# A change to a kernel

A Trainium2 kernel in raw Bass. Each change is traced through the code before it is run; then its result is given, and at the end why.

## The inputs

From the reference program:

~~~python
D_MODEL = 1024
BATCH = 1
SEQ = 1024
DEPTH = 1
HEAD_DIM = 64
MIX_WIDTH = D_MODEL
NSA_HEADS = (MIX_WIDTH // 2) // HEAD_DIM
NSA_KV_GROUPS = 2
NSA_GROUP_SIZE = NSA_HEADS // NSA_KV_GROUPS
NSA_WIDTH = NSA_HEADS * HEAD_DIM
NSA_KV_WIDTH = NSA_KV_GROUPS * HEAD_DIM
CMP_BLOCK = 32
CMP_STRIDE = 16
CMP_HIDDEN = 256
SEL_BLOCK = 64
SEL_TOPK = 16
SEL_FORCE = 1e4
WINDOW = 512
Q_BLOCK = 128
RWKV_HEADS = (MIX_WIDTH - NSA_WIDTH) // HEAD_DIM
RWKV_WIDTH = RWKV_HEADS * HEAD_DIM
DECAY_LORA = 64
AAA_LORA = 64
GATE_LORA = 128
RWKV_GN_EPS = 64e-5
D_FF = 2816
MEM_TOKENS = 256
MEM_HEADS = 4
MEM_HEAD_DIM = D_MODEL // MEM_HEADS
ROPE_THETA = 10000.0
NORM_EPS = 1e-6
NEG_INF = -1e30
NSA_SPLITS = (NSA_WIDTH,) + (NSA_KV_WIDTH,) * 6 + (3 * NSA_HEADS,)
RWKV_SPLITS = (RWKV_WIDTH,) * 3 + (DECAY_LORA, AAA_LORA, GATE_LORA)
NSA_COLS = sum(NSA_SPLITS)
RWKV_COLS = sum(RWKV_SPLITS)
IN_COLS = NSA_COLS + RWKV_COLS
kernel_name = 'hybrid_nsa_rwkv7_macaron_block'
~~~

The reference program's inputs, by name, type and shape:

~~~text
x: float32 [1, 1024, 1024]
mem: float32 [1, 256, 1024]
ffn1_pre_g: float32 [1, 1024]
ffn1_w_gate: float32 [1, 1024, 2816]
ffn1_w_up: float32 [1, 1024, 2816]
ffn1_w_down: float32 [1, 2816, 1024]
ffn1_post_g: float32 [1, 1024]
mix_pre_g: float32 [1, 1024]
w_in: float32 [1, 1024, 3096]
cmp_pe_k: float32 [1, 32, 64]
cmp_w1_k: float32 [1, 2048, 256]
cmp_w2_k: float32 [1, 256, 64]
cmp_pe_v: float32 [1, 32, 64]
cmp_w1_v: float32 [1, 2048, 256]
cmp_w2_v: float32 [1, 256, 64]
nsa_out_g: float32 [1, 512]
rwkv_mu: float32 [1, 1792]
rwkv_w0: float32 [1, 512]
rwkv_w2: float32 [1, 64, 512]
rwkv_a0: float32 [1, 512]
rwkv_a2: float32 [1, 64, 512]
rwkv_g2: float32 [1, 128, 512]
rwkv_k_k: float32 [1, 512]
rwkv_k_a: float32 [1, 512]
rwkv_r_k: float32 [1, 512]
rwkv_gn_g: float32 [1, 512]
rwkv_gn_b: float32 [1, 512]
w_out: float32 [1, 1024, 1024]
mix_post_g: float32 [1, 1024]
mem_pre_g: float32 [1, 1024]
mem_kv_g: float32 [1, 1024]
mem_wq: float32 [1, 1024, 1024]
mem_wk: float32 [1, 1024, 1024]
mem_wv: float32 [1, 1024, 1024]
mem_wo: float32 [1, 1024, 1024]
mem_post_g: float32 [1, 1024]
ffn2_pre_g: float32 [1, 1024]
ffn2_w_gate: float32 [1, 1024, 2816]
ffn2_w_up: float32 [1, 1024, 2816]
ffn2_w_down: float32 [1, 2816, 1024]
ffn2_post_g: float32 [1, 1024]
~~~

## The kernel

This version passes the check below. Parts that the changes do not touch are left out, as marked.

~~~python
from contextlib import ExitStack, contextmanager, nullcontext
import numpy as np
import concourse.bass as bass
from concourse import mybir
P = 128
F32 = mybir.dt.float32
F32R = mybir.dt.float32r
ALU = mybir.AluOpType
ACT = mybir.ActivationFunctionType
AX_X = mybir.AxisListType.X
D = 1024
T = 1024
KD = D // P
TT = T // P
HALF = 512
# ... lines 16 to 21 left out
    def sem(self, name):
        self.taken.append(self.nc.alloc_semaphore(name=name))
        return self.taken[-1]
# ... lines 25 to 59 left out
        self.taken = []
def sbuf(nc, ctx, name, shape, dt=F32):
# ... lines 62 to 69 stand in the diff
    PAIRS = F // (2 * P)
    LAST = PAIRS - 1
    before, after = first_gain is not None, next_gain is not None
# ... lines 73 to 76 left out
    with core.stage() as ctx:
        begun = raw is not None
# ... lines 79 to 85 stand in the diff
            work = sbuf(nc, ctx, f"{tag}_work", [P, 4, D])
        if junk is None:
            junk = sbuf(nc, ctx, f"{tag}_junk", [P, D], mybir.dt.bfloat16)
        stats = sbuf(nc, ctx, f"{tag}_stats", [P, 3, 3, TT])
        ps = psum(nc, ctx, f"{tag}_ps", [P, 8, HALF])
        def quarter(t, k, h):
            return t[:, 4 * k:4 * k + 4, h * HALF:(h + 1) * HALF]
        b11, b12, b21, b22 = ([quarter(t, k, h) for t in (hi, lo)] for k in range(2) for h in range(2))
        t1, t2, t3 = ([t_hi[n][:], t_lo[n][:]] for n in range(3))
        t4 = b12
        moving = (b11, b21, t2, t3, t4, t1, b22)
        x_first, xn_first, g_first = y[:, 0:4, :], y[:, 4:6, :], work[:, 0, :]
        r0, r1, r2 = (y[:, 2 * n:2 * n + 2, :].rearrange("p a (b n) -> p (a b) n", n=HALF) for n in range(3))
# ... lines 99 to 129 left out
        added = core.sems(f"{tag}_added", 4)
# ... lines 131 to 135 left out
        def of_norm(name):
            return [core.sem(f"{tag}_{name}{n}") for n in range(3)]
# ... lines 138 to 143 stand in the diff
        a_dram = kept_dram.rearrange("(c p) n -> p c n", p=P)
        def split_at(i, s):
            return i * 7 + (s - 2)
# ... lines 147 to 160 left out
        def banks(s):
            return ps[:, BANKS[s]:BANKS[s] + 2, :]
        def down_bank(m):
            return ps[:, 2 + m % 4, :]
        def part(m):
            return slice(None), m // 2, slice(m % 2 * HALF, (m % 2 + 1) * HALF)
        def x_of(t):
            return raw[:].rearrange("p n (a k) f -> p (n a) (k f)", a=2)[:, t % 4, :]
        def turn_bank(n, t, h):
            bank = (4, 5, 6, 7) if n == 0 else (0, 1, 6, 7)
# ... lines 171 to 176 stand in the diff
                if t >= 4:
                    sp.wait_ge(normed[0], t - 3)
                sp.dma_start(x_first[:, t % 4, :], x_in[of_tile(t), :]).then_inc(first_in[t % 4], 16)
            def load_pair(i):
                for n in range(2):
                    sp.dma_start(raw[:, n], gu_dram[n][:, :, bass.ds(i * 2 * P, 2 * P)]).then_inc(raw_in, 16)
            def keep_first(j, h):
                sp.wait_ge(first_prod[h], j + 1)
                sp.dma_start(kept_dram[j * P:(j + 1) * P, h * HALF:(h + 1) * HALF], c[:, 2 + h, 1, :]).then_inc(kept[2 + h], 16)
            def keep(i, e):
                j, h = (0, 1, 1, 0)[e], (0, 0, 1, 1)[e]
                sp.wait_ge(prod_done, silu_at(i, e))
                sp.dma_start(kept_dram[bass.ds(i * 2 * P + j * P, P), h * HALF:(h + 1) * HALF], c[:, e, 1, :]).then_inc(kept[e], 16)
# ... lines 190 to 195 left out
            if before:
                load_first(0)
                sp.dma_start(g_first, row(first_gain)).then_inc(first_gain_in, 16)
# ... lines 199 to 210 left out
            sp.wait_ge(split_lo, split_at(1, A22))
# ... lines 212 to 214 left out
            with sp.Fori(2, LAST) as i:
                keep(i - 1, C12)
                sp.wait_ge(split_lo, split_at(i, A22))
# ... lines 218 to 221 left out
            sp.wait_ge(split_lo, split_at(LAST, A22))
# ... lines 223 to 233 left out
            sp.wait_ge(down_lo, 4 * LAST - 2)
            load_d(LAST)
            sp.wait_ge(down_lo, 4 * LAST)
# ... lines 237 to 243 left out
            if after:
                sp.dma_start(g_next, row(next_gain)).then_inc(gains_in, 16)
# ... lines 246 to 258 left out
        def _(act):
            def first_hi(j):
                for k in range(2):
                    nc.scalar.copy(w_hi[:, 2 * j + k], w_of(j, k)).then_inc(split_hi, 1)
            def first_gate(j, h):
# ... lines 264 to 266 left out
                nc.scalar.activation(c[:, 2 + h, 0, :], ps[:, h, :], ACT.Silu).then_inc(first_silu[h], 1)
# ... lines 268 to 330 left out
            def rms(n, t, src, scale, at):
                if t:
                    act.wait_ge(summed[n], t)
                nc.scalar.activation(junk[:], src, ACT.Square, accum_out=stats[:, n, 0, t:t + 1]).then_inc(summed[n], 1)
# ... lines 335 to 377 left out
            pair(LAST, last=True)
            act.wait_ge(seven_mm, mm_at(LAST, S4))
# ... lines 380 to 383 left out
            with act.Fori(1, LAST // 2) as n:
                down_pair(n * 2, 0)
# ... lines 386 to 391 stand in the diff
                        act.wait_ge(added[m % 4], 4 * (LAST - 1) + m // 4 + 1)
                    rms(1, t, y[:, t, :], 4.0 / D, 2)
                t = step - 1
# ... lines 395 to 397 left out
                t = step - 3
# ... lines 399 to 401 left out
        def _(dve):
            def first_lo(j):
                for k in range(2):
                    dve.wait_ge(split_hi, 2 * j + k + 1)
                    nc.vector.tensor_tensor(w_lo[:, 2 * j + k], w_of(j, k), w_hi[:, 2 * j + k].bitcast(F32),
                                            ALU.subtract).then_inc(split_lo, 1)
            def first_product(j, h):
# ... lines 409 to 411 left out
                nc.vector.tensor_tensor(c[:, 2 + h, 1, :], ps[:, 2 + h, :], c[:, 2 + h, 0, :], ALU.mult).then_inc(first_prod[h], 1)
            def w_split(i, s):
                dve.wait_ge(split_hi, split_at(i, s))
                nc.vector.tensor_tensor(w_lo[:, SLOT[s]], operand(s), w_hi[:, SLOT[s]].bitcast(F32),
                                        ALU.subtract).then_inc(split_lo, 1)
            def w_sums(i):
                dve.wait_ge(raw_in, i * 32 + 32)
                nc.vector.tensor_tensor(s1, w_of(1, 0), w_of(1, 1), ALU.add).then_inc(summed_w, 1)
                dve.wait_ge(summed_w, i * 4 - 3)
                nc.vector.tensor_tensor(s2, s1, w_of(0, 0), ALU.subtract).then_inc(summed_w, 1)
                nc.vector.tensor_tensor(s3, w_of(0, 0), w_of(1, 0), ALU.subtract).then_inc(summed_w, 1)
                dve.wait_ge(summed_w, i * 4 - 2)
                nc.vector.tensor_tensor(s4, w_of(0, 1), s2, ALU.subtract).then_inc(summed_w, 1)
# ... lines 425 to 430 left out
            def x_split(n, t, src):
                dve.wait_ge(x_hi, n)
                nc.vector.tensor_tensor(t[1], src, t[0].bitcast(F32), ALU.subtract).then_inc(x_lo, 1)
# ... lines 434 to 484 left out
            def down_split(p, q, s):
# ... lines 486 to 489 left out
                nc.vector.tensor_tensor(l[q][at], src[:, n, :].rearrange("p (b n) -> p b n", b=2), h[q][at].bitcast(F32),
                                        ALU.subtract).then_inc(down_lo, 1)
            def add(p, m, first=False):
                dve.wait_ge(dn_mm[m % 4], p * 4 + (m // 4 + 1))
                if first:
# ... lines 495 to 497 left out
                    nc.vector.tensor_copy(y[part(m)], down_bank(m)).then_inc(added[m % 4], 1)
                else:
                    nc.vector.tensor_tensor(y[part(m)], down_bank(m), y[part(m)], ALU.add).then_inc(added[m % 4], 1)
# ... lines 501 to 518 left out
            def turned_lo(n, t):
                for h in range(2):
                    dve.wait_ge(hi_done[n], 2 * t + h + 1)
                    at = (slice(None), slice(4 * h, 4 * h + 4), of_tile(t))
                    nc.vector.tensor_tensor(lo[at], turn_bank(n, t, h), hi[at].bitcast(F32), ALU.subtract).then_inc(lo_done[n], 1)
# ... lines 524 to 543 left out
            if before:
# ... lines 545 to 547 left out
                dve.wait_ge(lo_done[0], 2 * TT)
# ... lines 549 to 561 left out
            with dve.Fori(2, LAST) as i:
                pair(i)
            pair(LAST, last=True)
            down_pair(0, 0, first=True)
            with dve.Fori(0, LAST // 2 - 1) as n:
                down_pair(n * 2 + 1, 1)
                down_pair(n * 2 + 2, 0)
# ... lines 569 to 574 stand in the diff
                    add(LAST - 1, 2 * t + 1)
                t = step - 1
# ... lines 577 to 596 left out
        def _(pe):
            def three(out, w, x, start, stop):
                (wh, wl), (xh, xl) = w, x
                nc.tensor.matmul(out, wh, xh, start=start, stop=False)
                nc.tensor.matmul(out, wh, xl, start=False, stop=False)
                return nc.tensor.matmul(out, wl, xh, start=False, stop=stop)
# ... lines 603 to 612 left out
            def seven(i, first=False):
                for s in range(7):
                    pe.wait_ge(split_lo, split_at(i, s))
# ... lines 616 to 635 left out
            def down(p, q, m, first=False, more=False, rest=False):
# ... lines 637 to 641 left out
                elif not first or m >= 4:
                    pe.wait_ge(added[m % 4], p * 4 + m // 4)
                elif m == 2:
                    pe.wait_ge(joined, joined_at(LAST, 4))
# ... lines 646 to 652 left out
            def turn(n, src, t):
                pe.wait_ge(normed[n], t + 1)
                if t >= 2:
                    pe.wait_ge(lo_done[n], 2 * (t - 1))
# ... lines 657 to 659 left out
            if before:
                for t in range(4):
                    turn(0, xn_first, t)
                pe.wait_ge(lo_done[0], 8)
# ... lines 664 to 668 left out
            if before:
                turn(0, xn_first, 6)
                turn(0, xn_first, 7)
                pe.wait_ge(lo_done[0], 2 * TT)
# ... lines 673 to 685 left out
            for m in range(4):
                down(LAST, 0, m, rest=True)
            for t in range(2, TT):
                if after and t >= 4:
                    turn(2, xn, t - 4)
                for m in (2 * t, 2 * t + 1):
                    down(LAST - 1, 1, m, more=True)
                    down(LAST, 0, m, rest=True)
# ... lines 694 to 699 stand in the diff
    eps = sbuf(nc, ctx, "eps", [P, 3])
    loaded, set_ = core.sem("ident_loaded"), core.sem("eps_set")
# ... lines 702 to 739 left out
CH = 64
NCH = T // CH
PAIRS = 4
RW = PAIRS * P
# ... lines 744 to 770 left out
def in_order(engine, takes, needs, lag=None, tiling=None):
    lag = lag or {}
    users = {e: [] for e in needs}
    for e, before in needs.items():
# ... lines 775 to 788 left out
    free, end, plan, now = dict.fromkeys(ready, 0.0), {}, [], None
# ... lines 790 to 797 left out
        free[eng] = at + takes[e]
# ... lines 799 to 810 left out
    def event(e, eng, us, *after):
        engine[e], takes[e], needs[e] = eng, us, [x for x in after if x]
# ... lines 813 to 888 left out
def attend_and_recur(core, tag, rot_hi, rot_lo, kc_hi_dram, kc_lo_dram, v_tok, vc_dram, gates,
# ... lines 890 to 896 left out
    with core.stage() as ctx:
# ... lines 898 to 935 left out
        ps = [psum(nc, ctx, f"{tag}_ps{j}", [P, 2, HALF]) for j in range(2)]
# ... lines 937 to 1248 left out
                def copy(dst, src):
                    nc.scalar.copy(dst, src).then_inc(by_act[j], 1)
# ... lines 1251 to 1379 left out
MIXED, PROJECTED, CHUNKS = 14, 25, 41
# ... lines 1381 to 1402 left out
def front_plan():
    engine, takes, needs, lag = {}, {}, {}, {}
    at = {kind: c for c, kind in enumerate(KINDS)}
    def event(e, eng, us, *after, late=HOP):
        engine[e], takes[e], needs[e], lag[e] = eng, us, [x for x in after if x], late
    def reader(use):
        return {"zw": ("sg", *use[1:]), "cum": ("dec", *use[1:]), "turn": ("tcopy", *use[1:]), "mturn": ("mlo", 0), "vturn": ("vcopy", *use[1:])}[use[0]]
    def room(use):
        n = WIDE_ORDER.index(use)
# ... lines 1412 to 1415 left out
    for c, (kind, p) in enumerate(KINDS):
        m = c - PROJECTED
# ... lines 1418 to 1426 stand in the diff
            if kind == "memk":
                event(("store_km", p), "sp", 0.2, ("evac", c), late=4.0)
            elif p == KD - 1:
                for t in range(2):
                    event(("vturn", t), "pe", 1.0, ("evac", c), room(("vturn", t)), ("mturn", 1))
# ... lines 1432 to 1438 stand in the diff
            room_for = {"k": ("res", p - 2), "r": ("store_ops", p - 2), "v": ("store_bonus", p - 2)}[kind]
        if c >= MIXED + 3:
            room_for = used(c - 3)
        event(("evac", c), "act", 2.4 if kind == "mixers" else 1.2, ("mm", c, 1), c and ("evac", c - 1), room_for,
              *([("norm", PAIRS - 1, 1), ("cum", PAIRS - 1, 1)] if c == MIXED + 2 else []))
        if c < MIXED:
            event(("mix", c), "dve", 1.35, ("evac", c), c and ("mix", c - 1))
    event(("tanh",), "act", 1.9, ("mix", 0))
# ... lines 1447 to 1490 left out
    for s in range(2):
# ... lines 1492 to 1497 left out
        event(("store_c", s), "sp", 0.3, ("cfin", s), late=3.0)
    event(("tables",), "sp", 0.3, ("res", 3), late=5.0)
    for n in range(6):
        event(("swap", n), "sp", 0.5, ("evac", at[("rot", n)]), *([("rot", n - 2)] if n >= 2 else [("store_ops", 3), ("bsum", 3, 1)]), late=4.0)
        event(("rot", n), "dve", 3.8, ("swap", n), ("tables",), n and ("rot", n - 1))
        event(("rhi", n), "act", 1.2, ("rot", n), n and ("rhi", n - 1), *([("store_rot", n - 2)] if n >= 2 else [("store_ops", 3), ("cum", 3, 1)]))
        event(("rlo", n), "dve", 1.3, ("rhi", n), *([("store_rot", n - 2)] if n >= 2 else [("bfin", 3), ("store_gate", 3)]))
# ... lines 1505 to 1511 stand in the diff
    at = {kind: c for c, kind in enumerate(KINDS)}
    DH, G, NB, HID, ST = 64, 2, 63, 256, 16
    NC = G * NB
    SMALL = 16 * 12
# ... lines 1516 to 1523 stand in the diff
        xr = sbuf(nc, ctx, f"{tag}_xr", [P, 3, T])
        vt = sbuf(nc, ctx, f"{tag}_vt", [P, 2, TT, P])
# ... lines 1526 to 1529 left out
        mu = sbuf(nc, ctx, f"{tag}_mu", [P, 2, MIXED])
# ... lines 1531 to 1535 left out
        c_w2s = sbuf(nc, ctx, f"{tag}_c_w2s", [P, 2, DH])
        c_hid = sbuf(nc, ctx, f"{tag}_c_hid", [P, 2, NC])
        c_tab = sbuf(nc, ctx, f"{tag}_c_tab", [DH, 2, NC])
# ... lines 1539 to 1546 stand in the diff
        cos, sin = dec[:, 0, :], dec[:, 1, :]
        w0 = xr[:, 2, 0:RW]
        tri, pairsum = xr[:, 2, RW + P:RW + 3 * P], xr[:, 2, RW + 3 * P:T]
        lora, glo = lg[:, 0, :], lg[:, 1, :]
        c_kv = krv[:, 0, 0:2, :]
        x_mem, g_mem, junk = krv[:, 1, 0:2, :], krv[:, 1, 2, :], dec[:, 2, :]
# ... lines 1553 to 1561 left out
        vec_step, hi_split, lo_split, multiplied, evacuated, mixed = (
# ... lines 1563 to 1582 left out
        def use_of(e):
            return WIDE_ORDER.index(e)
        def of_half(h):
# ... lines 1586 to 1591 stand in the diff
                return raw[:, slot]
            if slot < 4:
                return vt[:, slot - 2]
            return six[:, slot - 4, :].rearrange("p (k n) -> p k n", n=P)
        def home(c):
# ... lines 1597 to 1601 left out
            if kind in "krv":
                return krv[:, p % 2, "krv".index(kind), :]
# ... lines 1604 to 1607 left out
            return xr[:, (c - MIXED) % 3, :]
        @block.sync
        def _(sp):
# ... lines 1611 to 1624 stand in the diff
                if c == PROJECTED - 2:
                    for n in range(3):
# ... lines 1627 to 1629 left out
                if c in (PROJECTED - 2, PROJECTED):
                    for n in range(4):
                        lead(sp, "op", (c - PROJECTED + 2) * 2 + n)
                if c == CHUNKS - 8:
                    sp.wait_ge(multiplied, PROJECTED)
# ... lines 1635 to 1660 left out
            for e in plan:
# ... lines 1662 to 1674 left out
                elif e[0] == "store_ops":
                    p = e[1]
                    for n, tile in enumerate((dec[:, 2, :], rate, u, krv[:, p % 2, 1, :])):
                        sp.wait_ge(res_done, 4 * p + n + 1)
                        sp.dma_start(ops_dram[n, p * P:(p + 1) * P, :], tile).then_inc(op_stored[n] if n < 3 else r_stored[p % 2], 16)
                elif e[0] == "store_gate":
                    p = e[1]
                    sp.wait_ge(g_read, 2 * p + 2)
                    sp.dma_start(gate_dram[p * P:(p + 1) * P, :], g_gain).then_inc(gate_stored, 16)
                elif e[0] == "store_bonus":
                    p = e[1]
                    sp.wait_ge(bonus_done, p + 1)
                    sp.dma_start(bonus_dram[p * P:(p + 1) * P, :], krv[:, p % 2, 2, :]).then_inc(bonus_stored[p % 2], 16)
# ... lines 1688 to 1692 left out
                elif e[0] == "spread":
                    s = e[1]
                    sp.wait_ge(evacuated, MIXED + s + 1)
# ... lines 1696 to 1700 left out
                    for par in range(2):
                        for g in range(G):
                            sp.dma_start(c_kv[par * DH:(par + 1) * DH, g, 0:T - par], xr[g * DH:(g + 1) * DH, s % 3, par:T]).then_inc(spread_in[s], 16)
# ... lines 1704 to 1711 left out
                elif e[0] == "load_mem":
# ... lines 1713 to 1715 left out
                    for t in range(2):
                        sp.dma_start(x_mem[:, t, :], mem[of_tile(t), :]).then_inc(mem_in, 16)
                    sp.dma_start(g_mem, a["mem_kv_g"].rearrange("(o n) -> o n", o=1).broadcast_to([P, D])).then_inc(mem_in, 16)
                elif e[0] == "store_km":
                    p = e[1]
                    sp.wait_ge(evacuated, at[("memk", p)] + 1)
                    sp.dma_start(km[p * P:(p + 1) * P, :], km_sb[:, p, :]).then_inc(mem_stored, 16)
                elif e[0] == "store_vm":
                    sp.wait_ge(wide_read, use_of(("vturn", 1)) + 1)
                    sp.dma_start(vm.rearrange("(t p) c -> p t c", p=P), vm_sb).then_inc(mem_stored, 16)
# ... lines 1726 to 1730 left out
                elif e[0] == "swap":
                    n = e[1]
                    c = at[("rot", n)]
                    sp.wait_ge(evacuated, c + 1)
# ... lines 1735 to 1761 left out
            nc.gpsimd.memset(w2_full[64:P, :], 0.0).then_inc(w2_zeroed, 1)
        @block.tensor
# ... lines 1764 to 1775 stand in the diff
                    nc.tensor.matmul(dense_ps[:, b, cols], w_hi[:, b, k, :], lo[:, k, cols], start=False, stop=False)
                    mm = nc.tensor.matmul(dense_ps[:, b, cols], w_lo[:, b, k, :], hi[:, k, cols], start=False, stop=(k == KD - 1))
                if h:
                    mm.then_inc(multiplied, 1)
                elif c == PROJECTED - 1:
                    mm.then_inc(half_used, 1)
            def wide_free(use):
# ... lines 1783 to 1789 stand in the diff
                    pe.wait_ge(mem_lo, 2)
                b = c % 2
                out, rows = dense_ps[:, b, 0:2 * P], slice(0, 2 * P)
                for k in range(KD):
                    nc.tensor.matmul(out, w_hi[:, b, k, :], mem_h[:, k, rows], start=(k == 0), stop=False)
                    nc.tensor.matmul(out, w_hi[:, b, k, :], mem_l[:, k, rows], start=False, stop=False)
                    mm = nc.tensor.matmul(out, w_lo[:, b, k, :], mem_h[:, k, rows], start=False, stop=(k == KD - 1))
                mm.then_inc(multiplied, 1)
            for e in plan:
# ... lines 1799 to 1805 stand in the diff
                    for k in range(KD):
                        mm = nc.tensor.transpose(wide_ps[:, of_tile(k)], vT_sb[:, k, of_tile(e[1])], ident[:])
# ... lines 1808 to 1837 left out
                elif e[0] == "turn":
                    n = e[1]
                    if n < PAIRS:
                        c = at[("v", n)]
                        pe.wait_ge(mixed, c + 1)
                    else:
                        c = at[("val", n - PAIRS)] if n < PAIRS + 2 else at[("mixers", 0)]
                        pe.wait_ge(evacuated, c + 1)
# ... lines 1846 to 1849 left out
                elif e[0] == "rate":
                    p, h = e[1], e[2]
                    pe.wait_ge(small_in, SMALL + 16)
                    pe.wait_ge(mixed, 1)
                    if p:
                        pe.wait_ge(bonus_read, 2 * p - 1 + h)
                    nc.tensor.matmul(half_ps[h][:], w2[64:P, of_tile(p)], lora[64:P, of_half(h)], start=True, stop=True).then_inc(rate_mm, 1)
                elif e[0] == "norm":
# ... lines 1858 to 1860 left out
                    nc.tensor.matmul(half_ps[h][:], pairsum, sq[:, of_half(h)], start=True, stop=True).then_inc(norm_mm, 1)
                elif e[0] == "g":
# ... lines 1863 to 1865 left out
                    nc.tensor.matmul(half_ps[h][:], g2[:, of_tile(p)], glo[:, of_half(h)], start=True, stop=True).then_inc(g_mm, 1)
                elif e[0] == "bsum":
# ... lines 1868 to 1871 left out
                    nc.tensor.matmul(half_ps[h][:], rk_sum[:, p, :], sq[:, of_half(h)], start=True, stop=True).then_inc(sum_mm, 1)
# ... lines 1873 to 1896 left out
        def _(act):
            def room_at_home(c):
# ... lines 1899 to 1911 left out
                elif c >= MIXED + 3:
# ... lines 1913 to 1915 left out
                    elif kind == "rot":
                        act.wait_ge(lo_rotated, n + 1)
# ... lines 1918 to 1931 stand in the diff
                    act.wait_ge(multiplied, c + 1)
                    room_at_home(c)
                    if c < MIXED:
                        act.wait_ge(vec_step, 1)
                        z_chunk = (COLS[c] - 10 * P - 24) // P
                        nc.scalar.activation(home(c), dense_ps[:, c % 2, :], ACT.Copy, scale=mu[:, 1, z_chunk:z_chunk + 1]).then_inc(evacuated, 1)
                    elif c >= PROJECTED:
                        nc.scalar.copy(home(c), dense_ps[:, c % 2, 0:2 * P]).then_inc(evacuated, 1)
                    elif KINDS[c][0] == "mixers":
                        nc.scalar.activation(home(c), dense_ps[:, c % 2, :], ACT.Sigmoid).then_inc(evacuated, 1)
                    else:
                        nc.scalar.copy(home(c), dense_ps[:, c % 2, :]).then_inc(evacuated, 1)
                elif e[0] == "vcopy":
# ... lines 1945 to 1947 left out
                    nc.scalar.copy(vm_sb[:, t, :], wide_ps[:]).then_inc(wide_read, 1)
                elif e[0] == "msq":
# ... lines 1950 to 1955 left out
                    nc.scalar.activation(junk, x_mem[:, t, :], ACT.Square, accum_out=m_stats[:, 0, t:t + 1]).then_inc(mem_summed, 1)
# ... lines 1957 to 1959 left out
                elif e[0] == "mhi":
                    t = e[1]
                    if t == 0:
                        act.wait_ge(wide_mm, use_of(("mturn", 0)) + 1)
                        act.wait_ge(half_used, 1)
                        nc.scalar.copy(mem_h[:, :, 0:P], wide_ps[:].rearrange("p (k t) -> p k t", t=P)).then_inc(mem_hi, 1)
                    else:
                        act.wait_ge(mem_turned, 1)
                        for n in range(2):
                            nc.scalar.copy(mem_h[:, 4 * n:4 * n + 4, P:2 * P], half_ps[n][:].rearrange("p (k t) -> p k t", t=P)).then_inc(mem_hi, 1)
                elif e[0] == "tanh":
                    act.wait_ge(mixed, 1)
                    nc.scalar.activation(lora[0:64, :], lora[0:64, :], ACT.Tanh).then_inc(squashed, 1)
                elif e[0] == "sig_g":
                    act.wait_ge(mixed, 2)
                    nc.scalar.activation(glo, glo, ACT.Sigmoid).then_inc(squashed, 1)
                elif e[0] == "sg":
                    p = e[1]
                    act.wait_ge(raised, p + 1)
                    nc.scalar.activation(sg, wide_ps[:], ACT.Sigmoid).then_inc(wide_read, 1)
# ... lines 1980 to 2001 left out
                elif e[0] == "rsig":
# ... lines 2003 to 2006 left out
                    nc.scalar.activation(rate[:, of_half(h)], half_ps[h][:], ACT.Sigmoid, bias=vecs[:, 0, p:p + 1]).then_inc(rate_done, 1)
                elif e[0] == "sq":
                    p = e[1]
                    act.wait_ge(mixed, at[("k", p)] + 1)
# ... lines 2011 to 2013 left out
                elif e[0] == "root":
                    p, h = e[1], e[2]
                    act.wait_ge(norm_mm, 2 * p + h + 1)
                    nc.scalar.activation(sq[:, of_half(h)], half_ps[h][:], ACT.Sqrt).then_inc(rooted, 1)
                elif e[0] == "gr":
# ... lines 2019 to 2023 left out
                    nc.scalar.copy(g_of[:, of_half(h)], half_ps[h][:]).then_inc(g_copied, 1)
                    nc.scalar.activation(g_gain[:, of_half(h)], half_ps[h][:], ACT.Copy, scale=vecs[:, 4, p:p + 1]).then_inc(g_read, 1)
# ... lines 2026 to 2043 left out
        def _(dve):
            def first_steps():
                dve.wait_ge(small_in, SMALL + 16)
                nc.vector.tensor_scalar(mu[:, 1, :], mu[:, 0, :], -1.0, 1.0, ALU.mult, ALU.add).then_inc(vec_step, 1)
                nc.vector.tensor_scalar(one_ka[:], vecs[:, 2, :], -1.0, 1.0, ALU.mult, ALU.add).then_inc(vec_step, 1)
                nc.vector.tensor_tensor(rk_sum[:], vecs[:, 3, :].unsqueeze(2).broadcast_to([P, PAIRS, P]),
                                        pairsum.unsqueeze(1).broadcast_to([P, PAIRS, P]), ALU.mult).then_inc(vec_step, 1)
                dve.wait_ge(vec_step, 3)
            for e in plan:
                if e[0] == "zadd":
                    p = e[1]
                    dve.wait_ge(small_in, SMALL + 16)
# ... lines 2056 to 2067 stand in the diff
                    dve.wait_ge(evacuated, c + 1)
                    nc.vector.scalar_tensor_tensor(out=home(c)[:, 1:T], in0=dense_ps[:, c % 2, 0:T - 1], scalar=mu[:, 0, z_chunk:z_chunk + 1],
                                                   in1=home(c)[:, 1:T], op0=ALU.mult, op1=ALU.add).then_inc(mixed, 1)
# ... lines 2071 to 2077 left out
                elif e[0] == "mlo":
                    if e[1] == 0:
                        dve.wait_ge(mem_hi, 1)
                        nc.vector.tensor_tensor(mem_l[:, :, 0:P], wide_ps[:].rearrange("p (k t) -> p k t", t=P), mem_h[:, :, 0:P].bitcast(F32),
                                                ALU.subtract).then_inc(wide_read, 1)
                    else:
                        for n in range(2):
                            dve.wait_ge(mem_hi, 2 + n)
                            nc.vector.tensor_tensor(mem_l[:, 4 * n:4 * n + 4, P:2 * P], half_ps[n][:].rearrange("p (k t) -> p k t", t=P),
                                                    mem_h[:, 4 * n:4 * n + 4, P:2 * P].bitcast(F32), ALU.subtract).then_inc(mem_lo, 1)
                elif e[0] == "un":
                    p = e[1]
                    dve.wait_ge(rate_done, 2 * p + 2)
                    dve.wait_ge(mixed, at[("k", p)] + 1)
# ... lines 2092 to 2109 left out
                elif e[0] == "rk":
                    p = e[1]
                    dve.wait_ge(normed, p + 1)
                    dve.wait_ge(mixed, at[("r", p)] + 1)
# ... lines 2114 to 2127 left out
                elif e[0] == "bonus":
# ... lines 2129 to 2132 left out
                    dve.wait_ge(mixed, at[("v", p)] + 1)
                    nc.vector.tensor_tensor(v, half_ps[h][:], v, ALU.mult).then_inc(bonus_read, 1)
# ... lines 2135 to 2187 left out
def recurrence_tables():
# ... lines 2189 to 2193 left out
    late = same & (n[:, None] % CH <= n[None, :] % CH)
# ... lines 2195 to 2213 left out
    def event(e, eng, us, *after, late=HOP):
        engine[e], takes[e], needs[e], lag[e] = eng, us, [x for x in after if x], late
# ... lines 2216 to 2280 left out
        before = s >= 4 and i == 0 and ("values", (s - 4) // 16, (s - 4) // 4 % 4 * 2 + 1)
# ... lines 2282 to 2291 left out
def memory_tail(core, tag, a, oT, o_ms, yT, y_var, arena, gate_dram, bonus_dram, x1, x2, x3, km, vm, hi, lo, y, consts,
# ... lines 2293 to 2299 left out
    with core.stage() as ctx:
        w_hi = sbuf(nc, ctx, f"{tag}_wh", [P, KD, D], F32R)
        w_lo = sbuf(nc, ctx, f"{tag}_wl", [P, KD, D], F32R)
# ... lines 2303 to 2308 left out
        raw = [raw01[:, 0, :], raw01[:, 1, :], ops[:, 0, :], ops[:, 1, :]]
# ... lines 2310 to 2316 left out
        junk = prob[:].bitcast(mybir.dt.bfloat16).rearrange("p a t -> p (a t)")
        q = y[:].rearrange("p (h a) (c t) -> p h (a c) t", h=2, c=2)
        dense_ps = [psum(nc, ctx, f"{tag}_d{b}_ps", [P, HALF]) for b in range(4)]
# ... lines 2320 to 2326 left out
        hi_split, lo_split, w_used = s("hi_split"), s("lo_split"), s("w_used")
        multiplied = s("multiplied")
# ... lines 2329 to 2331 left out
        summed_y, rooted_y, inverse_y, scaled_y, added = (s(n) for n in ("summed_y", "rooted_y", "inverse_y", "scaled_y", "added"))
        summed_x, rooted_x, inverse_x, normed = (s(n) for n in ("summed_x", "rooted_x", "inverse_x", "normed"))
        turned, hi_done, lo_done = s("turned"), s("hi_done"), s("lo_done")
# ... lines 2335 to 2567 left out
        def _(dve):
# ... lines 2569 to 2572 left out
            for e in plan:
# ... lines 2574 to 2632 left out
                elif e[0] == "split_lo":
                    r, t = e[1], e[2]
                    n = TT * r + t
                    for h in range(2):
                        dve.wait_ge(hi_done, 2 * n + h + 1)
                        at = (slice(None), slice(4 * h, 4 * h + 4), of_tile(t))
                        nc.vector.tensor_tensor(lo[at], pair_ps[:, h, :].rearrange("p (c t) -> p c t", c=4), hi[at].bitcast(F32),
                                                ALU.subtract).then_inc(lo_done, 1)
# ... lines 2641 to 2652 left out
                elif e[0] == "o_lo":
                    half, c = e[1], e[2]
                    dve.wait_ge(o_hi, 8 * half + c + 1)
                    nc.vector.tensor_tensor(lo[:, c, half_of(half)], o_ps[:], hi[:, c, half_of(half)].bitcast(F32), ALU.subtract).then_inc(o_lo, 1)
def block_kernel(nc, a, out):
# ... lines 2658 to 2660 left out
    x0, mem, dst = f["x"], f["mem"], out[0]
    x1, x2, x3 = scratch("x1", (T, D)), scratch("x2", (T, D)), scratch("x3", (T, D))
# ... lines 2663 to 2669 left out
    gate_y, bonus_y = scratch("gate_y", (RW, T)), scratch("bonus_y", (RW, T))
    ops_dram = scratch("ops", (4, RW, T))
    act = scratch("act", f["ffn1_w_gate"].shape[::-1])
    km, vm = scratch("km", (D, 256)), scratch("vm", (256, D))
    core = Core(nc)
    with ExitStack() as ctx:
        consts = make_consts(core, ctx, f["ident_"])
        def ffn(n, hi, lo, y, x_in, x_out, **gains):
            ffn_products(core, f"f{n}", f[f"ffn{n}_w_gate"], f[f"ffn{n}_w_up"], f[f"ffn{n}_w_down"], act, hi, lo, y, consts,
                         x_in, x_out, f[f"ffn{n}_post_g"], **gains)
        with ExitStack() as mixer:
# ... lines 2681 to 2685 left out
            chunk_in, ops_in, q_in, mix_in = (core.lasting(*n) for n in (("chunk_in", 2), ("ops_in", 2), ("q_in", 3), ("mix_in", 2)))
            slab_in, (keys_in, gain_in, g_pre_in, pair_in) = core.lasting("slab_in", 4), core.lasting("early_in", 4)
            def first_chunks(sp, y):
                w_in = f["w_in"].rearrange("(k p) n -> p k n", p=P)
                for c in range(2):
                    sp.dma_start(y[:, c, :].rearrange("p (k n) -> p k n", n=P), w_in[:, :, COLS[c]:COLS[c] + P]).then_inc(chunk_in[c], 16)
            def first_keys(sp, kind, n):
# ... lines 2693 to 2711 left out
                for n, w in enumerate((f["ffn2_w_gate"], f["ffn2_w_up"])):
                    sp.dma_start(early[:, n], w.rearrange("(k p) n -> p k n", p=P)[:, :, 0:2 * P]).then_inc(pair_in, 16)
# ... lines 2714 to 2723 stand in the diff
            arena = sbuf(nc, mixer, "arena", [P, PAIRS + 1, T])
            y_var, o_ms = arena[:, 0:PAIRS, :], arena[:, PAIRS, :]
            early = sbuf(nc, mixer, "early", [P, 2, KD, 2 * P])
            attend_and_recur(core, "ar", rot_hi, rot_lo, kc_hi, kc_lo, v_tok, vc, gates,
                             ops_dram, rv_tok, end_decay, consts, f, hi, oT, o_ms, yT, y_var, ops, ops_in, keys_in, q_in, first_mix)
            core.clear()
            lo = sbuf(nc, mixer, "two_lo", [P, KD, T], F32R)
# ... lines 2731 to 2755 left out
~~~

## The check

Each version is built for the chip and then run in the instruction-level simulator with its race detector on. The run must end, and the outputs must be finite and agree with the reference within bounds. A version can fail by a data race, a semaphore race, a deadlock, NaN or inf, wrong values, a read of memory that it has not written, or a refusal by the build. The simulator fills memory that was never written with NaN and refuses most reads of bytes that still belong to an earlier tile.

## Change 1, to the kernel above

~~~diff
--- before.py
+++ after.py
@@ -62,8 +62,11 @@
     return ctx.enter_context(nc.sbuf_tensor(name, shape, dt))
 def psum(nc, ctx, name, shape, dt=F32):
     return ctx.enter_context(nc.psum_tensor(name, shape, dt))
+AHEAD_STEPS = (6, 7)
+def next_weights(both):
+    return [both[:, 2 * n:2 * n + 2].rearrange("p b n k f -> p b (n k) f") for n in range(2)]
 def ffn_products(core, tag, w_gate, w_up, w_down, kept_dram, hi, lo, y, consts, x_in, x_out, post_gain, first_gain=None, next_gain=None, work=None,
-                 raw=None, raw_in=None, junk=None, lead=None):
+                 raw=None, raw_in=None, junk=None, lead=None, ahead=None):
     nc = core.nc
     ident, eps = consts["ident"], consts["eps"]
     F = w_gate.shape[1]
@@ -79,7 +82,7 @@
         if not begun:
             raw, raw_in = sbuf(nc, ctx, f"{tag}_raw", [P, 2, KD, 2 * P]), core.sem(f"{tag}_raw_in")
         w_hi = sbuf(nc, ctx, f"{tag}_wh", [P, 4, 2, 4, P], F32R)
-        w_lo = sbuf(nc, ctx, f"{tag}_wl", [P, 4, 2, 4, P], F32R)
+        w_lo = ahead[0] if ahead else sbuf(nc, ctx, f"{tag}_wl", [P, 4, 2, 4, P], F32R)
         t_hi = [sbuf(nc, ctx, f"{tag}_t{n}h", [P, 4, HALF], F32R) for n in (1, 2, 3)]
         t_lo = [sbuf(nc, ctx, f"{tag}_t{n}l", [P, 4, HALF], F32R) for n in (1, 2, 3)]
         if work is None:
@@ -138,6 +141,7 @@
         summed, rooted, inverted, normed, turned, hi_done, lo_done = (
             of_norm(n) for n in ("summed", "rooted", "inverted", "normed", "turned", "hi_done", "lo_done"))
         scaled, x_added = core.sem(f"{tag}_scaled"), core.sem(f"{tag}_x_added")
+        ahead_hi, ahead_lo = core.sem(f"{tag}_ahead_hi"), core.sem(f"{tag}_ahead_lo")
         block = core.block(ctx)
         gu_dram = [w.rearrange("(k p) n -> p k n", p=P) for w in (w_gate, w_up)]
         d_dram = w_down.rearrange("(c p) n -> p c n", p=P)
@@ -171,6 +175,9 @@
             return ps[:, bank[t % 2 * 2 + h], :].rearrange("p (k t) -> p k t", t=P)
         def row(v):
             return v.rearrange("(o n) -> o n", o=1).broadcast_to([P, D])
+        if ahead:
+            next_hi, next_lo = next_weights(w_lo)
+            next_raw = y[:, 0:2, :].rearrange("p a (k n) -> p a k n", n=P)
         @block.sync
         def _(sp):
             def load_first(t):
@@ -386,6 +393,10 @@
                 down_pair(n * 2 + 1, 1)
             down_pair(LAST, 0)
             for step in range(TT + 3):
+                if ahead and step in AHEAD_STEPS:
+                    b = AHEAD_STEPS.index(step)
+                    act.wait_ge(ahead[1][b], 16)
+                    nc.scalar.copy(next_hi[:, b], next_raw[:, b]).then_inc(ahead_hi, 1)
                 t = step
                 if t < TT:
                     for m in (2 * t, 2 * t + 1):
@@ -569,6 +580,10 @@
             for s in range(4):
                 down_split(LAST, 0, s)
             for step in range(TT + 3):
+                if ahead and step in AHEAD_STEPS:
+                    b = AHEAD_STEPS.index(step)
+                    dve.wait_ge(ahead_hi, b + 1)
+                    nc.vector.tensor_tensor(next_lo[:, b], next_raw[:, b], next_hi[:, b].bitcast(F32), ALU.subtract).then_inc(ahead_lo, 1)
                 t = step
                 if t < TT:
                     add(LAST - 1, 2 * t)
@@ -694,6 +709,13 @@
             if after:
                 for t in range(4, TT):
                     turn(2, xn, t)
+                    if ahead and t - 4 < 2:
+                        b = t - 4
+                        pe.wait_ge(ahead_lo, b + 1)
+                        pe.wait_ge(lo_done[2], 8)
+                        pe.wait_ge(added[2 * b], 4 * LAST)
+                        for k in range(KD):
+                            three(ps[:, 2 + 2 * b, :], (next_hi[:, b, k, :], next_lo[:, b, k, :]), (hi[:, k, 0:HALF], lo[:, k, 0:HALF]), k == 0, k == KD - 1)
 def make_consts(core, ctx, ident_dram):
     nc = core.nc
     ident = sbuf(nc, ctx, "ident", [P, P])
@@ -1418,9 +1440,10 @@
         held = m >= 2 and SLOTS[:m].count(SLOTS[m]) and PROJECTED + m - 1 - SLOTS[m - 1::-1].index(SLOTS[m])
         free = [c >= 2 and ("w_lo", c - 2)] if m < 2 else [("w_lo", held)] if held else [("store_v", PAIRS + m - 2)] if m < 4 else [
             ("store_rot", 4), ("store_rot", 5)]
-        event(("load", c), "sp", 0.2, *free, c and ("load", c - 1), late=5.0)
-        event(("w_hi", c), "act", 1.1, ("load", c), c and ("w_hi", c - 1), c >= 2 and ("mm", c - 2, 1))
-        event(("w_lo", c), "dve", 1.3, ("w_hi", c), c and ("w_lo", c - 1))
+        event(("load", c), "sp", 0.2, *free, c and ("load", c - 1), late=0.0 if c < 2 else 5.0)
+        ahead = c < 2
+        event(("w_hi", c), "act", 0.0 if ahead else 1.1, ("load", c), c and ("w_hi", c - 1), c >= 2 and ("mm", c - 2, 1))
+        event(("w_lo", c), "dve", 0.0 if ahead else 1.3, ("w_hi", c), c and ("w_lo", c - 1))
         if c >= PROJECTED:
             event(("mm", c, 1), "pe", 3.0, ("w_lo", c), ("mm", c - 1, 1), ("evac", c - 2), ("mlo", 0), ("mlo", 1))
             event(("evac", c), "act", 0.45, ("mm", c, 1), ("evac", c - 1), ("hid", 1))
@@ -1432,7 +1455,7 @@
                     event(("vcopy", t), "act", 1.2, ("vturn", t))
                 event(("store_vm",), "sp", 0.2, ("vcopy", 1), late=4.0)
             continue
-        event(("mm", c, 0), "pe", 5.5, ("w_lo", c), c and ("mm", c - 1, 1), c >= 2 and ("mix" if c - 2 < MIXED else "evac", c - 2))
+        event(("mm", c, 0), "pe", 0.0 if ahead else 5.5, ("w_lo", c), c and ("mm", c - 1, 1), c >= 2 and ("mix" if c - 2 < MIXED else "evac", c - 2))
         event(("mm", c, 1), "pe", 5.5, ("mm", c, 0))
         room_for = None
         if c < MIXED and p >= 2:
@@ -1505,7 +1528,7 @@
         event(("store_rot", n), "sp", 0.3, ("rlo", n), late=5.0)
     return in_order(engine, takes, needs, lag)
 def project_and_prepare(core, tag, a, hi, lo, consts, gates, end_decay, rot_hi, rot_lo, v_tok, rv_tok, kc_hi_out, kc_lo_out, vc_out,
-                        ops_dram, gate_dram, bonus_dram, mem, km, vm, y, raw_in, lead):
+                        ops_dram, gate_dram, bonus_dram, mem, km, vm, y, both, raw_in, lead):
     nc = core.nc
     ident = consts["ident"]
     plan = front_plan()
@@ -1516,8 +1539,7 @@
     with core.stage() as ctx:
         raw = y[:, 0:2, :].rearrange("p a (k n) -> p a k n", n=P)
         krv = y[:, 2:8, :].rearrange("p (a n) t -> p a n t", n=3)
-        w_hi = sbuf(nc, ctx, f"{tag}_wh", [P, 2, KD, P], F32R)
-        w_lo = sbuf(nc, ctx, f"{tag}_wl", [P, 2, KD, P], F32R)
+        w_hi, w_lo = next_weights(both)
         six = sbuf(nc, ctx, f"{tag}_six", [P, 6, T])
         dec = sbuf(nc, ctx, f"{tag}_dec", [P, 3, T])
         lg = sbuf(nc, ctx, f"{tag}_lg", [P, 2, T])
@@ -1539,8 +1561,8 @@
         kc = sbuf(nc, ctx, f"{tag}_kc", [DH, 2, NC])
         kc_parts = sbuf(nc, ctx, f"{tag}_kc_parts", [DH, 2, NC])
         vc = sbuf(nc, ctx, f"{tag}_vc", [NB, G, DH])
+        wide_ps = psum(nc, ctx, f"{tag}_wide_ps", [P, T])
         dense_ps = psum(nc, ctx, f"{tag}_dense_ps", [P, 2, T])
-        wide_ps = psum(nc, ctx, f"{tag}_wide_ps", [P, T])
         half_ps = [psum(nc, ctx, f"{tag}_half{h}_ps", [P, HALF]) for h in range(2)]
         rate, sq, u, sg, g_of, g_gain = (six[:, n, :] for n in range(6))
         xs, r_hi, r_lo = six[:, 0:2, :], six[:, 2:4, :], six[:, 4:6, :]
@@ -1586,6 +1608,8 @@
             return slice(h * HALF, (h + 1) * HALF)
         def of_tile(t):
             return slice(t * P, (t + 1) * P)
+        def split_at(c):
+            return c - 1
         def raw_of(c):
             slot = SLOTS[c - PROJECTED] if c >= PROJECTED else c % 2
             if slot < 2:
@@ -1611,14 +1635,14 @@
             def load(c):
                 m = c - PROJECTED
                 if 4 <= m < 10:
-                    sp.wait_ge(lo_split, c - 4 + 1)
+                    sp.wait_ge(lo_split, split_at(c - 4))
                 elif m >= 10:
                     for b in range(2):
                         sp.wait_ge(rot_stored[b], 96)
                 elif m >= 2:
                     sp.wait_ge(v_stored[m % 2], 48)
-                elif c >= 2:
-                    sp.wait_ge(lo_split, c - 1)
+                elif c >= 4:
+                    sp.wait_ge(lo_split, split_at(c - 2))
                 weights = {"memk": wk_dram, "memv": wv_dram}.get(KINDS[c][0], w_dram)
                 if c >= 2:
                     sp.dma_start(raw_of(c), weights[:, :, COLS[c]:COLS[c] + P]).then_inc(raw_in[c % 2] if m < 0 else slab_in[m], 16)
@@ -1764,12 +1788,11 @@
         def _(pe):
             def mm_half(c, h):
                 if h == 0:
-                    pe.wait_ge(lo_split, c + 1)
-                    if c >= 2:
-                        if c - 2 < MIXED:
-                            pe.wait_ge(mixed, c - 1)
-                        else:
-                            pe.wait_ge(evacuated, c - 1)
+                    pe.wait_ge(lo_split, split_at(c))
+                    if c - 2 < MIXED:
+                        pe.wait_ge(mixed, c - 1)
+                    else:
+                        pe.wait_ge(evacuated, c - 1)
                 b, cols = c % 2, of_half(h)
                 for k in range(KD):
                     nc.tensor.matmul(dense_ps[:, b, cols], w_hi[:, b, k, :], hi[:, k, cols], start=(k == 0), stop=False)
@@ -1783,7 +1806,7 @@
                 if use_of(use):
                     pe.wait_ge(wide_read, use_of(use))
             def mem_product(c):
-                pe.wait_ge(lo_split, c + 1)
+                pe.wait_ge(lo_split, split_at(c))
                 pe.wait_ge(evacuated, c - 1)
                 if c == PROJECTED:
                     pe.wait_ge(wide_read, use_of(("mturn", 0)) + 1)
@@ -1799,7 +1822,8 @@
                 if e[0] == "mm" and e[1] >= PROJECTED:
                     mem_product(e[1])
                 elif e[0] == "mm":
-                    mm_half(e[1], e[2])
+                    if e[1] >= 2 or e[2]:
+                        mm_half(e[1], e[2])
                 elif e[0] == "vturn":
                     pe.wait_ge(evacuated, at[("memv", KD - 1)] + 1)
                     wide_free(e)
@@ -1918,14 +1942,13 @@
                     else:
                         act.wait_ge(wide_mm, use_of(("turn", PAIRS + (2 if kind == "mixers" else n))) + 1)
             for e in plan:
-                if e[0] == "w_hi":
+                if e[0] == "w_hi" and e[1] >= 2:
                     c = e[1]
                     if c < PROJECTED:
                         act.wait_ge(raw_in[c % 2], 16 * (c // 2 + 1))
                     else:
                         act.wait_ge(slab_in[c - PROJECTED], 16)
-                    if c >= 2:
-                        act.wait_ge(multiplied, c - 1)
+                    act.wait_ge(multiplied, c - 1)
                     nc.scalar.copy(w_hi[:, c % 2], raw_of(c)).then_inc(hi_split, 1)
                 elif e[0] == "evac":
                     c = e[1]
@@ -2056,12 +2079,13 @@
                     dve.wait_ge(wide_mm, use_of(("zw", p)) + 1)
                     tiles = wide_ps[:].rearrange("p (t c) -> p t c", c=P)
                     nc.vector.tensor_tensor(tiles, tiles, w0[:, of_tile(p)].unsqueeze(1).broadcast_to([P, TT, P]), ALU.add).then_inc(raised, 1)
+                elif e[0] == "w_lo" and e[1] < 2:
+                    if e[1] == 0:
+                        first_steps()
                 elif e[0] == "w_lo":
                     c = e[1]
-                    dve.wait_ge(hi_split, c + 1)
+                    dve.wait_ge(hi_split, split_at(c))
                     nc.vector.tensor_tensor(w_lo[:, c % 2], raw_of(c), w_hi[:, c % 2].bitcast(F32), ALU.subtract).then_inc(lo_split, 1)
-                    if c == 0:
-                        first_steps()
                 elif e[0] == "mix":
                     c = e[1]
                     z_chunk = (COLS[c] - 10 * P - 24) // P
@@ -2714,10 +2738,12 @@
             with ExitStack() as outer:
                 lo = sbuf(nc, outer, "one_lo", [P, KD, T], F32R)
                 y = sbuf(nc, outer, "one_y", [P, TT, D])
-                ffn(1, hi, lo, y, x0, x1, first_gain=f["ffn1_pre_g"], next_gain=f["mix_pre_g"], lead=lambda sp: first_chunks(sp, y))
+                both = sbuf(nc, outer, "one_w", [P, 4, 2, 4, P], F32R)
+                ffn(1, hi, lo, y, x0, x1, first_gain=f["ffn1_pre_g"], next_gain=f["mix_pre_g"], lead=lambda sp: first_chunks(sp, y),
+                    ahead=(both, chunk_in))
                 core.clear()
                 project_and_prepare(core, "fr", f, hi, lo, consts, gates, end_decay, rot_hi, rot_lo, v_tok, rv_tok, kc_hi, kc_lo, vc,
-                                    ops_dram, gate_y, bonus_y, mem, km, vm, y, chunk_in, first_keys)
+                                    ops_dram, gate_y, bonus_y, mem, km, vm, y, both, chunk_in, first_keys)
             core.clear()
             y = sbuf(nc, mixer, "y", [P, TT, D])
             oT, yT = y[:, 0:PAIRS, :], y[:, PAIRS:2 * PAIRS, :]
~~~

### Trace

1. Hunks in order.
 - `next_weights` views a `[P,4,2,4,P]` tile as two `[P,2,8,P]` halves. `ffn_products` gains `ahead`.
 - ffn `w_lo` becomes `ahead[0]`.
 - Semaphores `ahead_hi` and `ahead_lo` are added, with views `next_hi`, `next_lo` and `next_raw = y[:, 0:2]`.
 - ACT gets copies at steps 6 and 7, and DVE gets subtractions at the same steps.
 - PE gets 24 matmuls after `turn(2, xn, 4)` and 24 after turn 5, into `ps` banks 2 and 4.
 - `front_plan` costs become 0 for c < 2.
 - The front takes `both`; its own `w_hi` and `w_lo` tiles go.
 - `wide_ps` is allocated before `dense_ps`.
 - `split_at(c) = c - 1` renumbers the `hi_split` and `lo_split` waits.
 - `mm_half(0,0)`, `mm_half(1,0)` and the splits of c < 2 are skipped. `first_steps` stays on the w_lo event of c = 0.
 - `block_kernel` allocates `one_w` and passes `ahead=(both, chunk_in)`.

2. Shapes. `both[:, 0:2]` is [P,2,2,4,P]; "p b (n k) f" gives [P,2,8,P], and 2 and 4 are contiguous neighbours. `next_hi[:, b]` is [P,8,128], as is `next_raw[:, b]`. The tile is F32R, written by ACT and DVE with F32 sources in SBUF, the same form as the old splits. These operands are legal. Space: in the ffn the 16 KiB moves outward; in the front two tiles of 8 KiB are replaced by one of 16 KiB. Neither stage grows.

3. Do the early banks match? `ps` is `[P, 8, HALF]`, the whole PSUM, so the old stage holds banks 0 to 7. In the front `wide_ps` (4 KiB) takes banks 0 and 1, `dense_ps` banks 2 to 5, and the halves 6 and 7. `dense_ps[:, 0, 0:512]` is bank 2 and `dense_ps[:, 1, 0:512]` is bank 4. `ps[:, 2 + 2 * b, :]` gives 2 and 4, so they match.

4. Is bank 2 free when the product begins? `down_bank(m)` is 2 + m % 4, so bank 2 goes with `added[0]` and bank 4 with `added[2]`; the code waits on `added[2 * b]`. F = 2816 gives PAIRS = 11 and LAST = 10. ACT waits for `4 * (LAST - 1) + m // 4 + 1`: for m = 12 that is 36 + 3 + 1 = 40 = `4 * LAST`. The last two pairs share one group (`more`, `rest`), so 40 is the final count and the wait covers the last read of the bank. Turns for n = 2 use (0,1,6,7), disjoint from 2 and 4.

5. Are the moving operands ready? `hi[:, k, 0:HALF]` needs tiles 0 to 3. `turned_lo` increments `lo_done` twice a tile, so 8 is exactly four tiles, and each lo subtraction waited on its hi. Later tiles write columns from 512 up. `ahead_lo >= b + 1` covers the weights: next_hi by ACT, then next_lo by DVE after `ahead_hi`.

6. Does the new PE wait close a cycle? After turn 4, PE needs ahead_lo 1 and added[0] 40, both from DVE step 6, and tile 3's lo halves. DVE step 7 needs ahead_hi 2 from ACT step 7. If the turned tile is `step - 3`, step 8 needs turn 5, which comes after product 0, whose inputs are from steps up to 7. Step 9 needs turn 6, after product 1, which needs ahead_lo 2 and added[2] 40 from step 7. No cycle appears.

7. Could ACT wait for ever on `chunk_in[0]` at step 6? That depends on where sync calls `lead(sp)`, which lies in the lines left out. If it stood after the last output store, ACT would stop. The printed lines do not settle it; the choice of steps 6 and 7 fits a lead issued once y rows 0 and 1 are free.

8. Is `w_lo` free at step 6? PE reads it in `seven`; ACT has waited `act.wait_ge(seven_mm, mm_at(LAST, S4))`, and DVE follows through `ahead_hi`. PE still runs `down(LAST - 1, 1, m)` and `down(LAST, 0, m)` for m = 12 to 15. The storage of `h[q]` and `l[q]` is left out. It cannot be hi/lo, since turns write those during the same loop. Four parts of 16 KiB are needed; `w_hi` (16 KiB) plus the six t tiles (48 KiB) give exactly 64 KiB without `w_lo`. A use of `w_lo` there would race, and this stays an open risk.

9. Front counts. `hi_split` and `lo_split` now start at c = 2: after chunk c the count is c - 1 = `split_at(c)`. PE for (2,0) waits 1. DVE waits `hi_split` 1. Load c = 4 waits `split_at(2)` = 1, which guards slot 0. Load c = 2 and 3 need no wait, as the old reads of y rows 0 and 1 end with the ffn block. The old m case waited c - 4 + 1, now c - 5, consistent. `mem_product` agrees. The `raw_in[c % 2]` wait at c = 2 is 32: 16 from the lead and 16 from the load.

10. Removed waits. `mm_half` with h = 0 is now only for c >= 2, so the unguarded `mixed` wait is at least 1. `mm_half(0, 1)` waits for nothing, but its weights and hi/lo were finished in the previous block. Its bank, 3, had its last add before that block ended. `multiplied` still increments at h = 1, so ACT's `multiplied >= c + 1` and the w_hi guard `multiplied >= c - 1` hold. TensorE matmuls complete in order, by the Trainium skill's TensorE page, so `multiplied` 1 also covers the earlier half.

11. Accumulation bits. Product 0 starts with k == 0 in bank 2; `first_mm` clears only its own bank's quadrants, by the Trainium skill's PSUM page. `mm_half(0, 1)` starts in bank 3, so bank 2 keeps its data. The first wide use writes banks 0 and 1, and the halves 6 and 7. Nothing overwrites 2 or 4 before `evac` 0 and 1; chunk 2 waits for `mixed >= 1`.

12. Names: ACT reads `dense_ps[:, 0, :]`, whose first bank was written as `ps` in the previous stage. No store under the name `dense_ps` reaches it. A simulator that ties bytes to the writing tensor would refuse this read. The bytes are written and finite, and these are raw allocations without a runtime release, so the printed lines do not establish a refusal. It is the largest remaining risk beside step 8.

13. `first_steps` moved: DVE still runs it before the mixes that read mu, because the w_lo event of c = 0 precedes ("mix", 0) through mm and evac. ACT waits `vec_step >= 1` for evac 0, and DVE reaches that increment without needing ACT.

14. Weighing: the printed counts, banks and waits all close. The riskiest new access is the product into banks 2 and 4, read later as `dense_ps`; `pe.wait_ge(added[2 * b], 4 * LAST)` and the reordered allocation close it. Open are the cross-name read, down storage in `w_lo`, and the place of the lead. None follows from a printed line, so the forecast is a pass with moderate confidence.

Verdict before the run: it passes the check (chance of passing: 60 in 100).

### Result

The version read memory that it had not written, or went out of bounds.

~~~text
RuntimeError: Attempt to read data for psum tensor fr_dense_ps (id: 3) accessed memory that's potentially conflicting with
  - f1_ps (line 64, 
~~~

## Trying a fix

Step 12 found this: reading `fr_dense_ps` (id 3) meets bytes written as `f1_ps`, allocated by the `psum` helper's line 64; the message is cut there. Matching banks 2 and 4 are insufficient, so one PSUM tensor must outlive both stages, as `one_w` does.

~~~diff
--- before.py
+++ after.py
@@ -91,5 +91,5 @@
             junk = sbuf(nc, ctx, f"{tag}_junk", [P, D], mybir.dt.bfloat16)
         stats = sbuf(nc, ctx, f"{tag}_stats", [P, 3, 3, TT])
-        ps = psum(nc, ctx, f"{tag}_ps", [P, 8, HALF])
+        ps = ahead[2] if ahead else psum(nc, ctx, f"{tag}_ps", [P, 8, HALF])
         def quarter(t, k, h):
             return t[:, 4 * k:4 * k + 4, h * HALF:(h + 1) * HALF]
@@ -1529,5 +1529,5 @@
     return in_order(engine, takes, needs, lag)
 def project_and_prepare(core, tag, a, hi, lo, consts, gates, end_decay, rot_hi, rot_lo, v_tok, rv_tok, kc_hi_out, kc_lo_out, vc_out,
-                        ops_dram, gate_dram, bonus_dram, mem, km, vm, y, both, raw_in, lead):
+                        ops_dram, gate_dram, bonus_dram, mem, km, vm, y, both, shared_ps, raw_in, lead):
     nc = core.nc
     ident = consts["ident"]
@@ -1562,7 +1562,7 @@
         kc_parts = sbuf(nc, ctx, f"{tag}_kc_parts", [DH, 2, NC])
         vc = sbuf(nc, ctx, f"{tag}_vc", [NB, G, DH])
-        wide_ps = psum(nc, ctx, f"{tag}_wide_ps", [P, T])
-        dense_ps = psum(nc, ctx, f"{tag}_dense_ps", [P, 2, T])
-        half_ps = [psum(nc, ctx, f"{tag}_half{h}_ps", [P, HALF]) for h in range(2)]
+        wide_ps = shared_ps[:, 0:2, :].rearrange("p h n -> p (h n)")
+        dense_ps = shared_ps[:, 2:6, :].rearrange("p (b h) n -> p b (h n)", b=2)
+        half_ps = [shared_ps[:, 6 + h, :] for h in range(2)]
         rate, sq, u, sg, g_of, g_gain = (six[:, n, :] for n in range(6))
         xs, r_hi, r_lo = six[:, 0:2, :], six[:, 2:4, :], six[:, 4:6, :]
@@ -2740,9 +2740,10 @@
                 y = sbuf(nc, outer, "one_y", [P, TT, D])
                 both = sbuf(nc, outer, "one_w", [P, 4, 2, 4, P], F32R)
+                shared_ps = psum(nc, outer, "one_ps", [P, 8, HALF])
                 ffn(1, hi, lo, y, x0, x1, first_gain=f["ffn1_pre_g"], next_gain=f["mix_pre_g"], lead=lambda sp: first_chunks(sp, y),
-                    ahead=(both, chunk_in))
+                    ahead=(both, chunk_in, shared_ps))
                 core.clear()
                 project_and_prepare(core, "fr", f, hi, lo, consts, gates, end_decay, rot_hi, rot_lo, v_tok, rv_tok, kc_hi, kc_lo, vc,
-                                    ops_dram, gate_y, bonus_y, mem, km, vm, y, both, chunk_in, first_keys)
+                                    ops_dram, gate_y, bonus_y, mem, km, vm, y, both, shared_ps, chunk_in, first_keys)
             core.clear()
             y = sbuf(nc, mixer, "y", [P, TT, D])
~~~

The early products and the front's reads now name one tensor, `one_ps`. Its eight banks replace eight in each stage: wide 0 and 1, dense 2 to 5, halves 6 and 7, so the PSUM total is unchanged. The new risks are left-out lines that need a tensor rather than a view, and a race after that read that the first fault hid. Both look less likely than a pass. Chance of passing: 80 in 100.

The patched version passed the check.

The run confirms that the views are accepted and that neither the open `w_lo` race of step 8 nor the stall of step 7 shows; the patched version was not run on a chip. The patch changes only the owner of the bytes. By the banks worked out in step 3, the products and the reads touch the same addresses as before, so it satisfies the check's ownership rule and mends nothing that a chip would meet. It keeps the early products. It gives up separate PSUM tensors: a stray front read of other ffn leftovers in `one_ps` would no longer be refused by owner.

## Why change 1 failed

The deciding rule is the stated check's: most reads of bytes that still belong to an earlier tile are refused, whatever their value. Before the change, `mm_half(c, 0)` and `mm_half(c, 1)` wrote both halves as `dense_ps` before any read. A chip would likely be unharmed (not run): the Trainium skill's PSUM page says data and written-bits belong to physical PSUM, and with consecutive placement `dense_ps` starts at bank 2.

The trace in hindsight. Step 12 found the exact place, then set the refusal aside because the bytes are "written and finite" and the tensors are "raw allocations without a runtime release". Neither answers the stated check. Step 3 had shown that both names cover the same banks, and step 10 that only `h` = 1 is still issued at c = 0 and 1. With the check's rule, those facts gave this refusal before the run.

The diff also offered a contrast: the weights cross the stage boundary through one tensor, `both`, allocated in `outer`, while the PSUM result crosses it through two.

Step 14 listed "the reordered allocation" as a line that closes the risk. It aligns addresses and leaves ownership unchanged. Its sentence "None follows from a printed line" is false for the cross-name read: the two allocations, the skipped `mm_half` calls and the whole-slice read are all printed. The recounts in steps 4 and 9 hold: m = 12 gives 36 + 3 + 1 = 40, and `split_at(c)` matches counters that start at c = 2.

To carry over. When a change moves a write into an earlier stage and leaves its read in a later one, check that both go through one tensor that outlives both stages. Under this check, equal bank addresses are not enough.
